# A change to a kernel

A Trainium2 kernel in raw Bass. Each change is traced through the code before it is run; then its result is given, and at the end why.

## The inputs

From the reference program:

~~~python
D_MODEL = 1024
BATCH = 1
SEQ = 512
DEPTH = 1
C_CONV = 512
CONV_WIDTH = 31
RW_HEADS = 8
RW_HEAD_DIM = 64
RW_WIDTH = RW_HEADS * RW_HEAD_DIM
LORA_W = 32
LORA_A = 32
LORA_G = 96
N_BRANCH = 2
PK_HEADS = 8
PK_DIM = 256
PK_HALF = PK_DIM // 2
N_KEYS = 128
N_EXPERTS = N_KEYS * N_KEYS
PK_TOPK = 16
EXPERT_BLOCK = 128
NORM_EPS = 1e-6
LN_EPS = 1e-5
GN_EPS = 64e-5
COL_CONV = 2 * C_CONV
COL_RKV = 3 * RW_WIDTH
COL_LORA = LORA_W + LORA_A + LORA_G
COL_GATE = N_BRANCH * D_MODEL
D_IN = COL_CONV + COL_RKV + COL_LORA + COL_GATE
kernel_name = 'hybrid_conv_rwkv7_peer_block'
_drawn_inputs = setup_inputs
def setup_inputs(seed: int = 0) -> dict:
    key = jax.random.key(seed)
    ks = jax.random.split(key, 40)
    f32 = jnp.float32
    L = DEPTH
    def nrm(k, shape, std):
        return jax.random.normal(k, shape, f32) * std
    def ones_noise(k, shape, base=1.0):
        return base + 0.05 * jax.random.normal(k, shape, f32)
    return {
        'x': jax.random.normal(ks[0], (BATCH, SEQ, D_MODEL), f32),
        'norm_mix_g': ones_noise(ks[1], (L, D_MODEL)),
        'w_in': nrm(ks[2], (L, D_MODEL, D_IN), D_MODEL ** -0.5),
        'conv_dw': nrm(ks[3], (L, CONV_WIDTH, C_CONV), CONV_WIDTH ** -0.5),
        'conv_dw_b': nrm(ks[4], (L, C_CONV), 0.02),
        'conv_ln_g': ones_noise(ks[5], (L, C_CONV)),
        'conv_ln_b': nrm(ks[6], (L, C_CONV), 0.02),
        'conv_pw': nrm(ks[7], (L, C_CONV, D_MODEL), C_CONV ** -0.5),
        'conv_pw_b': nrm(ks[8], (L, D_MODEL), 0.02),
        'rw_mu': jax.random.uniform(ks[9], (L, COL_RKV + COL_LORA), f32),
        'rw_w0': jax.random.uniform(ks[10], (L, RW_WIDTH), f32, -5.0, -1.0),
        'rw_w2': nrm(ks[11], (L, LORA_W, RW_WIDTH), 0.3 * LORA_W ** -0.5),
        'rw_a0': nrm(ks[12], (L, RW_WIDTH), 0.1),
        'rw_a2': nrm(ks[13], (L, LORA_A, RW_WIDTH), LORA_A ** -0.5),
        'rw_g2': nrm(ks[14], (L, LORA_G, RW_WIDTH), LORA_G ** -0.5),
        'rw_k_k': ones_noise(ks[15], (L, RW_WIDTH), 0.85),
        'rw_k_a': ones_noise(ks[16], (L, RW_WIDTH)),
        'rw_r_k': nrm(ks[17], (L, RW_HEADS, RW_HEAD_DIM), 0.1),
        'rw_gn_g': ones_noise(ks[18], (L, RW_WIDTH)),
        'rw_gn_b': nrm(ks[19], (L, RW_WIDTH), 0.02),
        'rw_w_o': nrm(ks[20], (L, RW_WIDTH, D_MODEL), RW_WIDTH ** -0.5),
        'w_out': nrm(ks[21], (L, D_MODEL, D_MODEL), D_MODEL ** -0.5),
        'norm_ffn_g': ones_noise(ks[22], (L, D_MODEL)),
        'peer_wq': nrm(ks[23], (L, D_MODEL, PK_HEADS * PK_DIM), D_MODEL ** -0.5),
        'peer_keys': nrm(ks[24], (L, PK_HEADS, 2, N_KEYS, PK_HALF), PK_HALF ** -0.5),
        'peer_u': nrm(ks[25], (L, N_EXPERTS, D_MODEL), D_MODEL ** -0.5),
        'peer_v': nrm(ks[26], (L, N_EXPERTS, D_MODEL), 0.25),
        'norm_f_g': ones_noise(ks[27], (D_MODEL,)),
    }
def setup_inputs(seed=0):
    import zlib
    import numpy as np
    out = dict(_drawn_inputs(seed))
    spreads = {}
    factors = {'conv_dw_b': 3.136,
     'conv_ln_b': 4.842,
     'conv_pw_b': 3.677,
     'rw_w2': 5.589,
     'rw_a0': 3.529,
     'rw_k_k': 12.095,
     'rw_gn_g': 3.119,
     'rw_gn_b': 15.329,
     'conv_ln_g': 3.101,
     'norm_ffn_g': 3.207}
    for name, (base, spread) in spreads.items():
        noise = np.random.default_rng([zlib.crc32(name.encode()), seed]).standard_normal(out[name].shape)
        drawn = base * np.exp(spread * noise) if base else spread * noise
        out[name] = __import__('jax').numpy.asarray(drawn.astype(out[name].dtype))
    for name, factor in factors.items():
        out[name] = (out[name] * factor).astype(out[name].dtype)
    return out
~~~

## The kernel

This version passes the check below. Parts that the changes do not touch are left out, as marked.

~~~python
from contextlib import ExitStack
import numpy as np
import concourse.bass as bass
from concourse import mybir
F32 = mybir.dt.float32
F32R = mybir.dt.float32r
U32 = mybir.dt.uint32
U16 = mybir.dt.uint16
ALU = mybir.AluOpType
ACT = mybir.ActivationFunctionType
AX = mybir.AxisListType
P = 128
D, T = 1024, 512
DC = D // P
CB = 512 // P
TAPS = 31
HEADS, HD = 8, 64
CHUNK = 64
TT = T // P
LW, LA, LG = 32, 32, 96
PKH, TOPK, NK = 8, 16, 128
NORM_EPS, LN_EPS, GN_EPS = 1e-6, 1e-5, 64e-5
C_ID, C_M1024, C_M512, C_HEAD1, C_CENTER, C_IOTA = range(6)
# ... lines 24 to 34 left out
NVEC = _o
W_CONV, W_GATE, W_P, W_OUT, W_Q = 12, 20, 36, 44, 52
NW = 68
WRAW, WSPL = 4, 2
# ... lines 39 to 41 left out
PRE = 2
NG = NK // G
DT = TT - 1
# ... lines 45 to 51 left out
SR = 8
# ... lines 53 to 56 left out
def build(nc, xT, consts, smalls, sels, reset, vecs, wlora, wall, w2a2, g2, keysT, uT, u_tab, v_tab, gfrow,
          w_dram, g_dram, gate_dram, y):
    def at(name, kb, shape, dt=F32):
        return nc.alloc_sbuf_tensor_at(name, shape, dt, offset=16512 + int(kb * KB))
# ... lines 61 to 64 left out
    omu = at("omu", 5.6875, [P, 14])
    rst = at("rst", 6, [P, T])
    vec = at("vec", 8, [P, NVEC])
# ... lines 68 to 72 left out
    lwa = at("lwa", 68, [LW + LA, T])
    lgs = at("lgs", 70, [LG, T])
    glu = at("glu", 72, [P, CB, TAPS - 1 + T])
    knorm = at("knorm", 80.5, [P, TT, HEADS])
    pend = at("pend", 80.625, [P, TT, CB, 2])
# ... lines 78 to 84 stand in the diff
    xin = at("xin", 159, [P, DC, T])
    hH = at("hH", 93, [P, DC, T], F32R)
    hL = at("hL", 109, [P, DC, T], F32R)
    wH = at("wH", 141, [P, WSPL, DC, P], F32R)
    wL = at("wL", 149, [P, WSPL, DC, P], F32R)
    wlo = at("wlo", 125, [P, DC, LW + LA + LG])
    wloH = at("wloH", 130.25, [P, DC, LW + LA + LG], F32R)
    wloL = at("wloL", 135.5, [P, DC, LW + LA + LG], F32R)
    sq = at("sq", 191, [P, DC, T])
    root4 = at("root4", 80.90625, [P, TT])
    rs = at("rs", 179, [P, T])
# ... lines 96 to 192 left out
    def C(i):
        return cst[:, i, :]
    def vc(name, i=0, n=1, rows=P):
        o = VOFF[name] + i
        return vec[0:rows, o:o + n]
# ... lines 198 to 211 left out
    def tile(t):
        return slice(t * P, (t + 1) * P)
# ... lines 214 to 234 left out
    with ExitStack() as ctx:
        def sem(name):
            return ctx.enter_context(nc.semaphore(name))
        units = [ctx.enter_context(nc.psum_tensor(f"unit{i}", [P, 2, 512], F32)) for i in range(4)]
        bank = [units[i // 2][:, i % 2, :] for i in range(8)]
        filled = [sem(f"bank{i}_filled") for i in range(8)]
        taken = [sem(f"bank{i}_taken") for i in range(8)]
        turn = {}
        fills, takes = [0] * 8, [0] * 8
        s_cst, s_lora, s_small, s_keys = (sem(n) for n in
# ... lines 245 to 250 stand in the diff
        wloh_ready, wlol_ready = sem("wloh_ready"), sem("wlol_ready")
        dve_order, pool_order = sem("dve_order"), sem("pool_order")
        h_new, h_high, h_split = sem("h_new"), sem("h_high"), sem("h_split")
        sq_ready = sem("sq_ready")
        xg_high, xg_split = sem("xg_high"), sem("xg_split")
        zero_ready, idle_ready = sem("zero_ready"), sem("idle_ready")
        lerp_part, lora_part, lora_ready = (sem(n) for n in [
            "lerp_part", "lora_part", "lora_ready"])
# ... lines 259 to 298 left out
        def wait_filled(eng, name):
            eng.wait_ge(filled[turn[name][0]], turn[name][1])
        def wait_taken(eng, name):
            eng.wait_ge(taken[turn[name][0]], turn[name][2])
        def fill_sem(name):
            return filled[turn[name][0]]
        def take_sem(name):
            return taken[turn[name][0]]
        def ps(name):
            return bank[turn[name][0]]
# ... lines 309 to 311 left out
        def _(pe):
            def begin(name, b):
# ... lines 314 to 318 left out
                return bank[b]
# ... lines 320 to 334 left out
            def mm(out, lhsT, rhs, start=True, stop=True):
                return pe.matmul(out, lhsT, rhs, start=start, stop=stop, skip_group_check=True)
            def mm3(out, lH, lL, rH, rL, first, last):
                mm(out, lH, rH, first, False)
                mm(out, lH, rL, False, False)
                return mm(out, lL, rH, False, last)
            def high_then_low(o, n, xH, xL, k0, k1, parts=None):
                for k in range(k0, k1):
                    if k == 0:
                        pe.wait_ge(wh_ready, n + 1)
                    if k == 2 * DC:
                        pe.wait_ge(wl_ready, n + 1)
                    c = k // 2 if k < 2 * DC else k - 2 * DC
                    if parts is not None and k < 2 * DC and k % 2 == 0:
# ... lines 349 to 355 stand in the diff
                high_then_low(o, n, xH, xL, 0, 3 * DC, parts).then_inc(fill_sem(name), 1)
            def mean_square(name, b, total, nth):
                o = begin(name, b)
                pe.wait_ge(sum_grown, (nth + 1) * DC)
# ... lines 360 to 366 stand in the diff
                piece(n, 0, 12)
            def second_half(n):
                piece(n, 12, 3 * DC)
            def whole(n):
                first_half(n)
                second_half(n)
            def idle(count, n):
                for _ in range(count):
# ... lines 375 to 399 stand in the diff
            def key_norms():
                u = begin_unit("knorm")
                pe.wait_ge(kk_squared, CB)
                for t in range(TT):
                    for i in range(CB):
                        last = mm(u[:, 0, t * HEADS:(t + 1) * HEADS], sqk[:, i, tile(t)], sel[:, i, :],
                                  t == 0 and i == 0, t == TT - 1 and i == CB - 1)
                last.then_inc(fill_sem("knorm"), 1)
            def to_channels(o, col):
                for i in range(CB):
                    for q in range(2):
                        hd = q * CB + i
                        last = mm(o[half(q), i * P:(i + 1) * P], col[:, hd:hd + 1].broadcast_to([P, HD]), C(C_ID))
                return last
            def low_rank(t):
                u = begin_unit(f"zw{t}", f"za{t}")
                for i in range(CB):
                    cols = slice(i * P, (i + 1) * P)
                    last_w = mm(u[:, 0, cols], w2a2_s[0:LW, cols], lwa[0:LW, tile(t)])
                    last_a = mm(u[:, 1, cols], w2a2_s[LW:LW + LA, cols], lwa[LW:LW + LA, tile(t)])
                last_w.then_inc(fill_sem(f"zw{t}"), 1)
                last_a.then_inc(fill_sem(f"za{t}"), 1)
# ... lines 422 to 425 left out
            def products(t, which):
# ... lines 427 to 431 left out
                for k, (name, l, r) in enumerate(names):
                    for i in range(CB):
                        cols = slice(256 * k + HD * i, 256 * k + HD * i + HD)
                        for q, p in ((0, 0), (1, 1), (0, 1), (1, 0)):
                            last = mm(u[half(p), q, cols], f[l][half(q), i, half(p)], f[r][half(q), i, half(p)])
# ... lines 437 to 460 left out
            def blocks_of(u, k, hp, to, l, l_at, r, r_at):
                i, o, s = to[hp]
                assert l_at[hp][1] == r_at[hp][1] == i
                cols = slice(256 * k + HD * (s % 4), 256 * k + HD * (s % 4) + HD)
# ... lines 465 to 576 left out
            def centre(t):
                u = begin_unit(f"gc{t}")
                wait_taken(pe, f"SR{t}")
                mm(u[:, 0, :], C(C_CENTER), yt[:, :, tile(t)]).then_inc(fill_sem(f"gc{t}"), 1)
# ... lines 581 to 752 left out
            pe.wait_ge(h_split, 2 * DC)
            for k in range(2):
                o = begin(f"ht{k}", 6 + k)
                for c in range(DC // 2):
                    src = slice(c * P, (c + 1) * P)
# ... lines 758 to 800 left out
            with pe.Fori(0, WI) as i:
                for j in range(4):
                    for b in range(4):
# ... lines 804 to 807 left out
                        o = bank[6 + b % 2]
                        for k in range(4):
                            last = mm(o[:, k * P:(k + 1) * P], oh2[:, b, k, :], rh[:, b, k, :])
# ... lines 811 to 813 left out
            for t in range(DT):
                for c in range(DC):
                    last = mm(acc[t][:, c // 4, (c % 4) * P:(c % 4 + 1) * P], x1[:, c, tile(t)], C(C_ID),
# ... lines 817 to 819 left out
            def unit(q, g, final=False):
                pe.wait_ge(al_ready, G * q + g + 3)
                wait_low(pe, q, g)
                for t in range(DT):
                    for l, r in ((aH, vH), (aH, vL), (aL, vH)):
                        for k in range(2):
                            last = mm(acc[t][:, k, :], l[:, g, tile(t)], r[:, g, k * 512:(k + 1) * 512], False, final)
# ... lines 827 to 835 left out
            scores(NPRE, 0)
            scores(NPRE + 1, 1)
            with pe.Fori(0, NG // 2 - 1) as i:
                group(2 * i, True)
                group(2 * i + 1, True)
            group(NG - 2, True)
# ... lines 842 to 852 stand in the diff
            sp.dma_start(sml[:, :, :], smalls).then_inc(s_cst, 16)
            sp.dma_start(sel[:, :, :], sels).then_inc(s_cst, 16)
            sp.dma_start(rst[:, :], reset).then_inc(s_cst, 16)
            for s in range(2, WRAW):
                sp.dma_start(wraw[:, s, :, :], wall[s]).then_inc(w_loaded[s], 16)
# ... lines 858 to 864 left out
            def load_u(row, slot):
                src = uT[row] if isinstance(row, int) else uT[bass.ds(row, 1)].rearrange("o p c n -> p (o c) n")
                sp.dma_start(uraw[:, slot, :, :], src).then_inc(u_loaded[slot], 16)
# ... lines 868 to 876 left out
            def store_g(n, s):
                sp.wait_ge(gelu_ready, n + 3)
                dst = g_dram[n] if isinstance(n, int) else g_dram[bass.ds(n, 1)].rearrange("n p t -> p (n t)")
                sp.dma_start(dst, ge[:, s, :]).then_inc(g_stored[s], 16)
# ... lines 881 to 937 left out
            outs = [(t, cols) for t in (DT, *range(DT)) for cols in parts(t)]
            for n, (t, cols) in enumerate(outs):
                sp.wait_ge(y_ready, n + 1)
                sp.dma_start(y[t, :, cols], yo[:, t, cols]).then_inc(y_stored, 16)
            sp.wait_ge(y_stored, 16 * len(outs))
        @block.scalar
        def _(act):
            def fn(out, in_, f, **kw):
                return act.activation(out, in_, f, **kw)
            def root(out, name, k):
                return fn(out, ps(name)[:, :], ACT.Sqrt, bias=vc("eps", k))
# ... lines 949 to 954 left out
            def split_h(n):
# ... lines 956 to 958 left out
                if n >= WSPL:
                    wait_filled(act, wjob(n - WSPL))
                fn(wH[:, n % WSPL, :, :], wraw[:, n % WRAW, :, :], ACT.Copy).then_inc(wh_ready, 1)
            act.wait_ge(zero_ready, 1)
            fn(root4[:, 0:1], glu[:, 0, 0:1], ACT.Sqrt)
            for c in range(DC):
# ... lines 965 to 983 stand in the diff
            fn(lgs[:, :], lgs[:, :], ACT.Sigmoid).then_inc(lora_ready, 1)
            def decay_and_a(t):
                if t:
                    act.wait_ge(feats_ready, t)
                for name, dst, col in (("zw", ld, "w0"), ("za", aa, "a0")):
                    wait_filled(act, f"{name}{t}")
                    for i in range(CB):
                        last = fn(dst[:, i, :], pu(f"{name}{t}")[:, name == "za", i * P:(i + 1) * P], ACT.Sigmoid,
                                  bias=vc(col, i))
                    last.then_inc(take_sem(f"{name}{t}"), 1)
                for i in range(CB):
                    fn(kn[:, i, :], k_in[:, i, tile(t)], ACT.Copy, scale=vc("kk", i))
                wait_taken(act, f"za{t}")
                for i in range(CB):
                    last = fn(k2[:, i, :], aa[:, i, :], ACT.Identity, scale=vc("ka", i), bias=omka[:, i:i + 1])
                last.then_inc(affine_ready, 1)
            def r_scaled(t):
                if t:
                    wait_filled(act, f"rk{t - 1}")
                for i in range(CB):
                    last = fn(pk[:, i, :], r_in[:, i, tile(t)], ACT.Copy, scale=vc("rk", i))
                last.then_inc(rr_ready, 1)
            def exps(t):
                act.wait_ge(cum_ready, t + 1)
                fn(em[:, :, :], cum[:, :, :], ACT.Exp, scale=DECAY)
# ... lines 1009 to 1017 stand in the diff
                        wait_taken(act, f"w{i}")
                        fn(sqk[:, i, :], k_in[:, i, :], ACT.Square, scale=vc("kk", i)).then_inc(kk_squared, 1)
                elif n == 5:
                    wait_taken(act, "knorm")
                    fn(knorm[:, :, :], knorm[:, :, :], ACT.Sqrt).then_inc(kk_root, 1)
# ... lines 1023 to 1029 left out
            def after_fill(n):
                wait_filled(act, f"w{n}")
                if n >= W_GATE:
# ... lines 1033 to 1035 left out
                    fn(gst[:, k % 2, :], ps(f"w{n}")[:, :], ACT.Sigmoid).then_inc(take_sem(f"w{n}"), 1)
                elif n % 2 == 0:
                    if n > W_CONV:
                        wait_taken(act, f"w{n - 1}")
                    fn(sgb[:, :], ps(f"w{n}")[:, :], ACT.Sigmoid).then_inc(take_sem(f"w{n}"), 1)
                split_h(n + 2)
            def token_copies(t):
                s = t % 2
                for k, (name, dst) in enumerate((("nktT", nm[s][:, :, 0:HD]), ("vT", v_tok[s][:, :, :]),
                                                 ("beT", bm[s][:, :, 0:HD]), ("keT", ke_tok[s][:, :, :]))):
                    wait_filled(act, f"{name}{t}")
                    fn(heads(dst), pu(f"{name}{t}")[:, k % 2, :].rearrange("p (c q n) -> p q c n", q=2, n=HD),
                       ACT.Copy).then_inc(take_sem(f"{name}{t}"), 1)
            def value_copies(a, b):
                for k, t in enumerate((a, b)):
                    wait_filled(act, f"MV{t}")
                    fn(nm[t % 2][:, :, HD:], pu(f"MV{t}")[:, k, :].rearrange("p (c n) -> p c n", n=HD),
                       ACT.Copy).then_inc(take_sem(f"MV{t}"), 1)
            def inverse_copies(lv, a, b):
                for i, t in enumerate((a, b)):
                    for k, (name, dst) in enumerate((("N", nn), ("NT", nt))):
# ... lines 1057 to 1059 left out
                        cols = 256 * (i if lv in (0, 4) else k)
                        fn(dst[t % 2][:, :, :].rearrange("p (q c) n -> p q (c n)", q=2),
                           pu(f"{name}{lv}_{t}")[:, :, cols:cols + 256], ACT.Copy).then_inc(
                               take_sem(f"{name}{lv}_{t}"), 1)
            def solved_copy(t):
                wait_filled(act, f"WS{t}")
                fn(ws[t % 2][:, :, :].rearrange("p a b -> p (a b)"), pu(f"WS{t}")[:, :, :].rearrange("p a b -> p (a b)"),
                   ACT.Copy).then_inc(take_sem(f"WS{t}"), 1)
            def input_copies(t):
                wait_filled(act, f"Y{t}")
                fn(bst[t % 2][:, :, :, :].rearrange("p a b c -> p a (b c)"), pu(f"B{t}")[:, :, 0:256],
                   ACT.Copy).then_inc(take_sem(f"B{t}"), 1)
                wait_taken(act, f"rk{t}")
                fn(by_chunk(yt, t), pu(f"Y{t}")[:, :, 256:].rearrange("p q (c n) -> p q c n", n=CHUNK),
                   ACT.Copy).then_inc(take_sem(f"Y{t}"), 1)
# ... lines 1075 to 1079 left out
            def centred(t):
# ... lines 1081 to 1083 left out
                src = pu(f"gc{t}")[:, 0, :].rearrange("p (c n) -> p c n", n=P)
                fn(gsq[:, :, :], src, ACT.Square).then_inc(ysq_ready, 1)
                fn(yt[:, :, tile(t)], src, ACT.Copy).then_inc(take_sem(f"gc{t}"), 1)
            def group_root(t):
                wait_filled(act, f"gv{t}")
                fn(gdev[:, t, :], pu(f"gv{t}")[:, 0, 0:HEADS], ACT.Sqrt, bias=vc("eps", 2), scale=1.0 / HD).then_inc(
                    take_sem(f"gv{t}"), 1)
            def o_split(t):
                wait_taken(act, f"gg{t}")
                fn(oH[:, :, tile(t)], yt[:, :, tile(t)], ACT.Copy).then_inc(o_high, 1)
# ... lines 1094 to 1161 left out
            fn(cdev[:, :], pu("cvar")[:, 0, 0:TT], ACT.Sqrt, bias=vc("eps", 1)).then_inc(take_sem("cvar"), 1)
# ... lines 1163 to 1166 left out
            for i in range(CB):
# ... lines 1168 to 1171 left out
                fn(csig[:, i, :], cy[:, i, :], ACT.Sigmoid, scale=vc("lng", i), bias=vc("lnb", i)).then_inc(cy_act, 1)
                fn(cy[:, i, :], cy[:, i, :], ACT.Identity, scale=vc("lng", i), bias=vc("lnb", i)).then_inc(cy_act, 1)
            o_split(2)
            after_fill(33)
            for i in range(CB):
                act.wait_ge(cy_swish, i + 1)
                fn(cyH[:, i, :], cy[:, i, :], ACT.Copy).then_inc(cy_high, 1)
# ... lines 1179 to 1181 left out
            for d in range(DC):
# ... lines 1183 to 1185 left out
                fn(mixH[:, d, :], mm_[:, d % 2, :], ACT.Copy).then_inc(mix_high, 1)
            for d in range(DC):
# ... lines 1188 to 1190 left out
                fn(xgH[:, d, :], x1[:, d, :], ACT.Copy, scale=vc("gffn", d)).then_inc(xg_high, 1)
# ... lines 1192 to 1194 left out
            fn(identr[:, :], C(C_ID), ACT.Copy).then_inc(ident_ready, 1)
            for m in range(2 * PKH):
# ... lines 1197 to 1199 left out
                fn(qt[:, m % 2, :], ps(f"q{m}")[:, :], ACT.Copy).then_inc(take_sem(f"q{m}"), 1)
# ... lines 1201 to 1204 left out
                elif 2 <= m < DC + 2:
                    act.wait_ge(h_new, DC + m - 1)
                    fn(h2H[:, m - 2, :], h2f[:, m - 2, :], ACT.Copy).then_inc(h_high, 1)
                if m == 2 * PKH - 2:
                    act.wait_ge(wl_ready, NW)
                    act.wait_ge(u_loaded[0], 16)
                    fn(uH[:, 0, :, :], uraw[:, 0, :, :], ACT.Copy).then_inc(uh_ready, 1)
            wait_filled(act, "rt")
            fn(rtok[:, :], ps("rt")[:, 0:TT], ACT.Copy).then_inc(take_sem("rt"), 1)
            for name, dst in (("ht", h2T), ("xs", accs)):
                for k in range(2):
                    wait_filled(act, f"{name}{k}")
                    fn(dst[:, k * 512:(k + 1) * 512], ps(f"{name}{k}")[:, :], ACT.Copy).then_inc(
                        take_sem(f"{name}{k}"), 1)
            def u_high(n, lap, slot):
# ... lines 1220 to 1222 left out
                fn(uH[:, slot % 2, :, :], uraw[:, slot, :, :], ACT.Copy).then_inc(uh_ready, 1)
            def gelu(n, s):
                act.wait_ge(scores_done, n + 1)
                fn(ge[:, s, :], bank[4 + s][:, 0:TD], ACT.Gelu).then_inc(gelu_ready, 1)
# ... lines 1227 to 1243 left out
            def across_copy(j, name):
                wait_filled(act, name)
                fn(et[:, j, :], ps(name)[:, 0:TD], ACT.Copy).then_inc(take_sem(name), 1)
# ... lines 1247 to 1262 left out
            def w_batches(i, j):
                for b in range(4):
                    act.wait_ge(wmm_done, 4 + 16 * i + 4 * j + b + 1)
                    o = 4 * (4 * (j % 2) + b)
                    fn(wst[:, j // 2, :, o:o + 4].rearrange("p e t -> p t e"),
                       bank[6 + b % 2][:, :].rearrange("p (t e) -> p t e", t=4), ACT.Copy).then_inc(wst_ready, 1)
# ... lines 1269 to 1280 left out
            def a_high(q, g):
                act.wait_ge(act_ready, G * q + g + 1 + G)
                act.wait_ge(unit_done, G * q + g + 1)
                fn(aH[:, g, :], af[:, g % 2, :], ACT.Copy).then_inc(ah_ready, 1)
            def v_high(q, g):
                act.wait_ge(v_loaded[g], 16 * q + 16)
                act.wait_ge(unit_done, G * q + g + 1)
                fn(vH[:, g, :], vraw[:, g, :], ACT.Copy).then_inc(vh_ready, 1)
# ... lines 1289 to 1319 left out
            def square_sum(n, t, src):
                if n:
                    act.wait_ge(squared, n)
                fn(sqj[:, :], src, ACT.Square, accum_out=ssq[:, t:t + 1]).then_inc(squared, 1)
                act.wait_ge(squared, n + 1)
                fn(rsf[:, t:t + 1], ssq[:, t:t + 1], ACT.Sqrt, bias=vc("eps", 0), scale=1.0 / D).then_inc(rooted, 1)
# ... lines 1326 to 1331 left out
        def _(dve):
# ... lines 1333 to 1339 left out
            tt, tsc, stt = dve.tensor_tensor, dve.tensor_scalar, dve.scalar_tensor_tensor
            def split_l(n):
                if n >= NW:
                    return
                dve.wait_ge(wh_ready, n + 1)
                if n == 2:
                    dve.wait_ge(wl_ready, n)
                tt(wL[:, n % WSPL, :, :], wraw[:, n % WRAW, :, :], wH[:, n % WSPL, :, :], ALU.subtract).then_inc(
                    wl_ready, 1)
            dve.memset(zeros[:, :], 0.0).then_inc(idle_ready, 1)
            dve.memset(glu[:, :, 0:TAPS - 1], 0.0).then_inc(zero_ready, 1)
            def grow_sum(nth, total, sqt, c):
                dve.wait_ge(sq_ready, nth * DC + c + 1)
                if c:
                    dve.wait_ge(sum_grown, nth * DC + c)
                    tt(total[:, :], total[:, :], sqt[:, c % 2, :], ALU.add).then_inc(sum_grown, 1)
                else:
                    dve.tensor_copy(total[:, :], sqt[:, 0, :]).then_inc(sum_grown, 1)
            dve.wait_ge(sq_ready, 2)
            tt(rs[:, :], sq[:, 0, :], sq[:, 1, :], ALU.add).then_inc(sum_grown, 2)
            for c in range(2, DC):
# ... lines 1361 to 1371 stand in the diff
                    stt(h[:, c, :], xin[:, c, :], vc("gmix", c), bank[3][:, :], ALU.mult, ALU.mult).then_inc(h_new, 1)
# ... lines 1373 to 1386 stand in the diff
                    dve.wait_ge(exps_ready, t)
                tick(dve.tensor_tensor_scan(flat(cum[:, :, :]), rst[:, :], flat(ld[:, :, :]), 0.0, ALU.mult, ALU.add))
                after()
                tt(ld[:, :, :], cum[:, :, :], ld[:, :, :], ALU.subtract).then_inc(cum_ready, 1)
                dve.wait_ge(affine_ready, t + 1)
                tick(tt(k2[:, :, :], k_in[:, :, tile(t)], k2[:, :, :], ALU.mult))
            def key_unit(t):
                dve.wait_ge(affine_ready, t + 1)
                wait_filled(dve, f"knb{t}")
                stt(flat(kn[:, :, :]), flat(kn[:, :, :]), -1.0, pu(f"knb{t}")[:, 0, :], ALU.mult, ALU.mult).then_inc(
                    take_sem(f"knb{t}"), 1)
            def features_b(t, beside=None):
# ... lines 1399 to 1402 left out
                b_ = tick(stt(flat(bh[:, :, :]), flat(kn[:, :, :]), -1.0, flat(aa[:, :, :]), ALU.mult, ALU.mult))
# ... lines 1404 to 1415 left out
                ends = pend[:, t].unsqueeze(3).broadcast_to([P, CB, 2, CHUNK])
# ... lines 1417 to 1419 left out
                after(b_)
                tick(tt(chunks(be), chunks(bh), ends, ALU.mult))
                dve.wait_ge(rk_ready, t + 1)
                tt(r_in[:, :, tile(t)], r_in[:, :, tile(t)], ep[:, :, :], ALU.mult).then_inc(feats_ready, 1)
            def flat(a):
# ... lines 1425 to 1431 stand in the diff
                    tsc(flat(knorm[:, :, :]), pu("knorm")[:, 0, 0:TT * HEADS], 1e-24, None, ALU.max).then_inc(
                        take_sem("knorm"), 1)
                elif n == 5:
                    dve.wait_ge(kk_root, 1)
                    dve.reciprocal(flat(knorm[:, :, :]), flat(knorm[:, :, :])).then_inc(knorm_ready, 1)
# ... lines 1437 to 1445 left out
            def taps(k):
                for i, j in tap_order[done_taps[0]:done_taps[0] + k]:
                    done_taps[0] += 1
                    if j == 0:
                        wait_taken(dve, f"w{W_CONV + 2 * i + 1}")
                        ins = tsc(cy[:, i, :], glu[:, i, 0:T], vc("dw", i * TAPS), vc("dwb", i), ALU.mult, ALU.add)
                    else:
                        after(last_tap[i])
                        ins = stt(cy[:, i, :], glu[:, i, j:j + T], vc("dw", i * TAPS + j), cy[:, i, :],
                                  ALU.mult, ALU.add)
# ... lines 1456 to 1459 left out
            def after_fill(n):
                if n < W_GATE and n % 2:
# ... lines 1462 to 1464 left out
                    tt(glu[:, i, TAPS - 1:], ps(f"w{n}")[:, :], sgb[:, :], ALU.mult).then_inc(take_sem(f"w{n}"), 1)
                split_l(n + 2)
            def part(name, k):
                return pu(name)[:, :, 256 * k:256 * k + 256].rearrange("p q (c n) -> p q c n", n=HD)
            def masks(t, which):
                s = t % 2
                if which == 0:
                    wait_filled(dve, f"MT{t}")
                    tt(heads(nn[s][:, :, :]), part(f"M{t}", 0), small(S_E1), ALU.mult).then_inc(take_sem(f"M{t}"), 1)
                    tt(heads(lt[s][:, :, :]), part(f"MT{t}", 1), small(S_STRICT), ALU.mult).then_inc(
# ... lines 1475 to 1482 left out
                elif which == 2:
                    wait_filled(dve, f"rb{t}")
                    for k, (name, dst, m) in enumerate((("ak", mak[s][:, :, :], S_STRICT),
                                                        ("rb", bm[s][:, :, HD:], S_INCL))):
                        tt(heads(dst), part(f"{name}{t}", k), small(m), ALU.mult).then_inc(take_sem(f"{name}{t}"), 1)
                else:
                    wait_filled(dve, f"rk{t}")
                    tt(heads(mrk[s][:, :, :]), part(f"rq{t}", 0), small(S_INCL), ALU.mult).then_inc(
# ... lines 1491 to 1506 left out
            def transfers(t, mark):
                src = pu(f"at{t}")[:, :, :].rearrange("p q (c n) -> p q c n", n=P)
                wait_filled(dve, f"rt{t}")
                after(mark)
                tt(trans[t % 2][:, :, :, :], src[:, :, :, 0:HD], trans[t % 2][:, :, :, :], ALU.add).then_inc(
                    take_sem(f"at{t}"), 1)
                tt(by_chunk(r_in, t), src[:, :, :, HD:], by_chunk(r_in, t), ALU.add).then_inc(take_sem(f"rt{t}"), 1)
            def chained(c):
# ... lines 1515 to 1519 left out
                tt(flat(state[(c + 1) % 4][:, :, :]), pu(f"CH{c}")[:, 0, 0:256], flat(bst[t % 2][:, p, :, :]),
                   ALU.add).then_inc(take_sem(f"CH{c}"), 1)
            def state_added(t):
                wait_filled(dve, f"SR{t}")
                wait_taken(dve, f"Y{t}")
                if t:
                    dst, src = yt[:, :, tile(t)], pu(f"SR{t}")[:, 0, :].rearrange("p (c n) -> p c n", n=P)
                else:
                    dst = yt[:, :, CHUNK:P]
                    src = pu(f"SR{t}")[:, 0, :].rearrange("p (c n) -> p c n", n=P)[:, :, CHUNK:]
                tt(dst, src, dst, ALU.add).then_inc(take_sem(f"SR{t}"), 1)
            def group_inverse(t):
                wait_taken(dve, f"gv{t}")
                dve.reciprocal(gdev[:, t, :], gdev[:, t, :]).then_inc(gdev_ready, 1)
# ... lines 1534 to 1547 left out
            def o_low(t):
                dve.wait_ge(o_high, t + 1)
                tt(oL[:, :, tile(t)], yt[:, :, tile(t)], oH[:, :, tile(t)], ALU.subtract).then_inc(o_ready, 1)
# ... lines 1551 to 1645 left out
            dve.reciprocal(cdev[:, :], cdev[:, :]).then_inc(cdev_ready, 1)
# ... lines 1647 to 1665 left out
            for i in range(CB):
                dve.wait_ge(cy_high, i + 1)
                tt(cyL[:, i, :], cy[:, i, :], cyH[:, i, :], ALU.subtract).then_inc(cy_ready, 1)
# ... lines 1669 to 1671 left out
            def mix_low(d):
                dve.wait_ge(mix_high, d + 1)
                tt(mixL[:, d, :], mm_[:, d % 2, :], mixH[:, d, :], ALU.subtract).then_inc(mix_ready, 1)
            for d in range(DC):
# ... lines 1676 to 1679 left out
                stt(ma[:, :], ps(f"pw{d}")[:, :], vc("pwb", d), sga[:, d % 2, :], ALU.add, ALU.mult).then_inc(
                    take_sem(f"pw{d}"), 1)
                wait_filled(dve, f"wo{d}")
                tt(mb[:, :], ps(f"wo{d}")[:, :], sgw[:, d % 2, :], ALU.mult).then_inc(take_sem(f"wo{d}"), 1)
# ... lines 1684 to 1687 left out
                tt(mm_[:, d % 2, :], ma[:, :], mb[:, :], ALU.add).then_inc(mixed, 1)
                split_l(W_P + d + 2)
                mix_low(d)
            for d in range(DC):
                dve.wait_ge(xr_loaded, 16)
                wait_filled(dve, f"wout{d}")
                tt(x1[:, d, :], ps(f"wout{d}")[:, :], x1[:, d, :], ALU.add).then_inc(take_sem(f"wout{d}"), 1)
# ... lines 1695 to 1697 left out
                stt(xgL[:, d, :], x1[:, d, :], vc("gffn", d), xgH[:, d, :], ALU.mult, ALU.subtract).then_inc(xg_split, 1)
# ... lines 1699 to 1706 left out
            for m in range(2 * PKH):
                if m < DC:
                    stt(h2f[:, m, :], x1[:, m, :], vc("gffn", m), rs2[:, :], ALU.mult, ALU.mult).then_inc(h_new, 1)
# ... lines 1710 to 1732 left out
            def gates_below_best():
                tick(dve.tensor_copy(gsum[:, :, :], best[:, :, :, 0]))
                after()
                tt(rows, rows, bc(flat_sum, TOPK), ALU.subtract).then_inc(best_sub, 1)
# ... lines 1737 to 1744 left out
            dve.wait_ge(h_split, 2 * DC)
# ... lines 1746 to 1792 left out
            stt(idx[:, :], ee[:, DT, 0, :], float(NK), ee[:, DT, 1, :], ALU.mult, ALU.add).then_inc(idx_ready, 1)
            def u_low(n, slot):
                dve.wait_ge(uh_ready, n + 1)
                tt(uL[:, slot % 2, :, :], uraw[:, slot, :, :], uH[:, slot % 2, :, :], ALU.subtract).then_inc(
                    ul_ready, 1)
            wait_filled(dve, "e1T")
            dve.tensor_copy(et[:, 0, :], ps("e1T")[:, 0:TD]).then_inc(take_sem("e1T"), 1)
# ... lines 1800 to 1816 left out
            def weigh(i, par, g):
# ... lines 1818 to 1823 left out
                src = gl[:, par, g, :] if g < PRE else ge[:, g - PRE, :]
                tt(af[:, g % 2, :].rearrange("p (b t) -> p b t", t=T_W), src.rearrange("p (b t) -> p b t", t=T_W),
                   wg[:, par, :, g, :], ALU.mult).then_inc(act_ready, 1)
            def a_low(q, g):
                dve.wait_ge(ah_ready, G * q + g + 1)
                tt(aL[:, g, :], af[:, g % 2, :], aH[:, g, :], ALU.subtract).then_inc(al_ready, 1)
            def v_low(q, g):
# ... lines 1831 to 1833 left out
                tt(vL[:, g, :], vraw[:, g, :], vH[:, g, :], ALU.subtract).then_inc(vl_dve, 1)
# ... lines 1835 to 1898 left out
            for n, t in enumerate((DT, *range(DT))):
# ... lines 1900 to 1902 left out
                src = accs[:, :] if t == DT else acc[t][:, :, :].rearrange("p a b -> p (a b)")
# ... lines 1904 to 2024 left out
def kernel(x, norm_mix_g, w_in, conv_dw, conv_dw_b, conv_ln_g, conv_ln_b, conv_pw, conv_pw_b,
# ... lines 2026 to 2048 left out
    mu = np.asarray(rw_mu)[0]
    mu_krv = np.concatenate([mu[512 * "rkv".index(name):][:512] for name in KRV])
    dw = np.asarray(conv_dw)[0].reshape(TAPS, CB, P).transpose(2, 1, 0).reshape(P, CB * TAPS)
    cols = {"gmix": columns(norm_mix_g[0]), "dw": dw, "dwb": columns(conv_dw_b[0]), "lng": columns(conv_ln_g[0]),
# ... lines 2053 to 2081 left out
    args["g_dram"] = nc.dram_tensor("g_dram", (NPRE, P, TD), F32, kind="Internal").ap()
# ... lines 2083 to 2087 left out
~~~

## The check

Each version is built for the chip and then run in the instruction-level simulator with its race detector on. The run must end, and the outputs must be finite and agree with the reference within bounds. A version can fail by a data race, a semaphore race, a deadlock, NaN or inf, wrong values, a read of memory that it has not written, or a refusal by the build. The simulator fills memory that was never written with NaN and refuses most reads of bytes that still belong to an earlier tile.

## Change 1, to the kernel above

~~~diff
--- before.py
+++ after.py
@@ -78,7 +78,10 @@
     gdev = at("gdev", 80.75, [P, TT, HEADS])
     cdev = at("cdev", 80.875, [P, TT])
     cy = at("cy", 81, [P, CB, T])
-    zeros = at("zeros", 81, [P, T])
+    zeros = at("zeros", 175, [P, T])
+    x0H = [at(f"x0H{i}", o, [P, CB, T], F32R) for i, o in enumerate((44, 60))]
+    x0L = [at(f"x0L{i}", o, [P, CB, T], F32R) for i, o in enumerate((81, 181))]
+    scaled = [at(f"scaled{i}", 191 + 2 * i, [P, T]) for i in range(3)]
     w2a2_s = at("w2a2_s", 89, [LW + LA, 512])
     g2_s = at("g2_s", 91, [LG, 512])
     x1 = at("x1", 191, [P, DC, T])
@@ -245,6 +248,8 @@
                                           ["cst_loaded", "lora_loaded", "small_loaded", "keys_loaded"])
         s_x = [sem(f"x{i}_loaded") for i in range(4)]
         s_first, inverse4, rs_spread = sem("first_loaded"), sem("inverse4"), sem("rs_spread")
+        s_vec, x0_high, x0_split, scaled_ready = (sem(n) for n in ["vec_loaded", "x0_high", "x0_split", "scaled_ready"])
+        factor_kept = sem("factor_kept")
         sum_grown = sem("sum_grown")
         w_loaded = [sem(f"w{i}_loaded") for i in range(WRAW)]
         wh_ready, wl_ready = sem("wh_ready"), sem("wl_ready")
@@ -349,7 +354,8 @@
                         pe.wait_ge(parts, c + 1)
                     w = wH if k < 2 * DC else wL
                     x = xL if k < 2 * DC and k % 2 else xH
-                    last = mm(o[:, :], w[:, n % WSPL, c, :], x[:, c, :], k == 0, k == 3 * DC - 1)
+                    x = x[c // CB][:, c % CB, :] if isinstance(x, list) else x[:, c, :]
+                    last = mm(o[:, :], w[:, n % WSPL, c, :], x, k == 0, k == 3 * DC - 1)
                 return last
             def project(name, b, n, xH, xL, parts=None):
                 o = begin(name, b)
@@ -360,7 +366,8 @@
                 mm(o[:, :], C(C_M1024), total[:, :]).then_inc(filled[b], 1)
             def piece(n, k0, k1):
                 o = begin(f"w{n}", 6 + n % 2) if k0 == 0 else bank[6 + n % 2]
-                last = high_then_low(o, n, hH, hL, k0, k1)
+                xH, xL = (hH, hL) if n else (x0H, x0L)
+                last = high_then_low(o, n, xH, xL, k0, k1, h_split if n == 1 else None)
                 if k1 == 3 * DC:
                     last.then_inc(fill_sem(f"w{n}"), 1)
             def first_half(n):
@@ -375,25 +382,31 @@
                     mm(bank[7][:, 0:n], zeros[:, 0:P], zeros[:, 0:n])
             pe.wait_ge(idle_ready, 1)
             idle(8, T)
-            pe.wait_ge(s_first, 32)
+            pe.wait_ge(s_first, 16)
             o = begin("ms1", 0)
             pe.wait_ge(sum_grown, DC)
             for t in range(TT):
                 last = mm(o[:, t:t + 1], rs[:, tile(t)], C(C_M1024)[:, 0:1], t == 0, t == TT - 1)
             last.then_inc(fill_sem("ms1"), 1)
-            idle(1, 256)
-            pe.wait_ge(inverse4, 1)
-            for t in range(TT):
-                last = mm(bank[3][:, tile(t)], root4[:, t:t + 1].broadcast_to([P, P]), C(C_ID))
-            last.then_inc(rs_spread, 1)
-            idle(3, T)
-            pe.wait_ge(wlol_ready, 1)
             lora = [(begin(name, b)[0:n, :], slice(lo, lo + n))
                     for name, b, lo, n in (("lora_a", 1, 0, LW + LA), ("lora_b", 2, LW + LA, LG))]
             for c in range(DC):
-                pe.wait_ge(h_split, c + 1)
-                last_a, last_b = [mm3(o, wloH[:, c, cols], wloL[:, c, cols], hH[:, c, :], hL[:, c, :],
-                                      c == 0, c == DC - 1) for o, cols in lora]
+                if c == 3:
+                    pe.wait_ge(inverse4, 1)
+                    for b in (3, 4):
+                        for t in range(TT):
+                            last = mm(bank[b][:, tile(t)], root4[:, t:t + 1].broadcast_to([P, P]), C(C_ID))
+                        last.then_inc(rs_spread, 1)
+                if c == 0:
+                    pe.wait_ge(wloh_ready, 1)
+                pe.wait_ge(x0_split, c + 1)
+                for o, cols in lora:
+                    for x in (x0H, x0L):
+                        mm(o, wloH[:, c, cols], x[c // CB][:, c % CB, :], c == 0 and x is x0H, False)
+            pe.wait_ge(wlol_ready, 1)
+            for c in range(DC):
+                last_a, last_b = [mm(o, wloL[:, c, cols], x0H[c // CB][:, c % CB, :], False, c == DC - 1)
+                                  for o, cols in lora]
             last_a.then_inc(fill_sem("lora_a"), 1)
             last_b.then_inc(fill_sem("lora_b"), 1)
             pe.wait_ge(s_cst, 48)
@@ -842,11 +855,11 @@
             group(NG - 1, False)
         @block.sync
         def _(sp):
+            sp.dma_start(vec[:, :], vecs).then_inc(s_vec, 16)
             for i in range(4):
                 part = slice(2 * i, 2 * i + 2)
                 sp.dma_start(xin[:, part, :], xT[:, part, :]).then_inc(s_x[i], 16)
             sp.dma_start(cst[:, :, :], consts).then_inc(s_first, 16)
-            sp.dma_start(vec[:, :], vecs).then_inc(s_first, 16)
             sp.dma_start(wlo[:, :, :], wlora).then_inc(s_lora, 16)
             for s in range(2):
                 sp.dma_start(wraw[:, s, :, :], wall[s]).then_inc(w_loaded[s], 16)
@@ -965,19 +978,29 @@
                 if c % 2 == 0:
                     act.wait_ge(s_x[c // 2], 16)
                 fn(sq[:, c, :], xin[:, c, :], ACT.Square).then_inc(sq_ready, 1)
+            def x0_high_of(c):
+                fn(x0H[c // CB][:, c % CB, :], xin[:, c, :], ACT.Copy, scale=vc("gmix", c)).then_inc(x0_high, 1)
+            act.wait_ge(s_vec, 16)
+            for c in range(3):
+                x0_high_of(c)
             act.wait_ge(s_lora, 16)
             fn(wloH[:, :, :], wlo[:, :, :], ACT.Copy).then_inc(wloh_ready, 1)
+            for c in range(3, 5):
+                x0_high_of(c)
             wait_filled(act, "ms1")
-            act.wait_ge(s_first, 32)
             fn(root4[:, :], ps("ms1")[:, 0:TT], ACT.Sqrt, bias=vc("eps", 0)).then_inc(take_sem("ms1"), 1)
+            for c in range(5, DC):
+                x0_high_of(c)
             split_h(0)
             split_h(1)
+            act.wait_ge(rs_spread, 2)
+            fn(rs[:, :], bank[4][:, :], ACT.Copy).then_inc(factor_kept, 1)
             for c in range(DC):
                 act.wait_ge(h_new, c + 1)
                 fn(hH[:, c, :], h[:, c, :], ACT.Copy).then_inc(h_high, 1)
             for name, dst, n, col in (("lora_a", lwa, LW + LA, 12), ("lora_b", lgs, LG, 13)):
-                wait_filled(act, name)
-                fn(dst[0:n, :], ps(name)[0:n, :], ACT.Copy, scale=omu[0:n, col:col + 1]).then_inc(lora_part, 1)
+                act.wait_ge(scaled_ready, col - 11)
+                fn(dst[0:n, :], scaled[col - 12][0:n, :], ACT.Copy, scale=omu[0:n, col:col + 1]).then_inc(lora_part, 1)
             wait_taken(act, "lora_a")
             fn(lwa[0:LW, :], lwa[0:LW, :], ACT.Tanh).then_inc(lora_ready, 1)
             wait_taken(act, "lora_b")
@@ -1009,9 +1032,13 @@
                 fn(ep[:, :, :], cum[:, :, :], ACT.Exp, scale=-DECAY)
                 fn(ld[:, :, :], ld[:, :, :], ACT.Exp, scale=-DECAY).then_inc(exps_ready, 1)
             for n in range(W_CONV):
-                wait_filled(act, f"w{n}")
+                if n:
+                    wait_filled(act, f"w{n}")
+                else:
+                    act.wait_ge(scaled_ready, 3)
                 dst = {"k": k_in, "r": r_in, "v": v_in}[KRV[n // CB]]
-                fn(dst[:, n % CB, :], ps(f"w{n}")[:, :], ACT.Copy, scale=omu[:, n:n + 1]).then_inc(lerp_part, 1)
+                src = ps(f"w{n}")[:, :] if n else scaled[2][:, :]
+                fn(dst[:, n % CB, :], src, ACT.Copy, scale=omu[:, n:n + 1]).then_inc(lerp_part, 1)
                 split_h(n + 2)
                 if n == 3:
                     for i in range(CB):
@@ -1361,11 +1388,16 @@
                 dve.wait_ge(sq_ready, c + 1)
                 dve.wait_ge(sum_grown, c)
                 tt(rs[:, :], rs[:, :], sq[:, c, :], ALU.add).then_inc(sum_grown, 1)
-            dve.wait_ge(s_first, 32)
+            dve.wait_ge(s_vec, 16)
             tick(tsc(omka[:, :], vc("ka", 0, CB), -1.0, 1.0, ALU.mult, ALU.add))
             tick(tsc(omu[:, :], vc("mu", 0, 14), -1.0, 1.0, ALU.mult, ALU.add))
-            wait_taken(dve, "ms1")
-            dve.reciprocal(root4[:, :], root4[:, :]).then_inc(inverse4, 1)
+            for c in range(DC):
+                if c == 4:
+                    wait_taken(dve, "ms1")
+                    dve.reciprocal(root4[:, :], root4[:, :]).then_inc(inverse4, 1)
+                dve.wait_ge(x0_high, c + 1)
+                stt(x0L[c // CB][:, c % CB, :], xin[:, c, :], vc("gmix", c), x0H[c // CB][:, c % CB, :],
+                    ALU.mult, ALU.subtract).then_inc(x0_split, 1)
             dve.wait_ge(rs_spread, 1)
             for c in range(DC + 1):
                 if c < DC:
@@ -1373,14 +1405,22 @@
                 if c:
                     dve.wait_ge(h_high, c)
                     tt(hL[:, c - 1, :], h[:, c - 1, :], hH[:, c - 1, :], ALU.subtract).then_inc(h_split, 1)
-            for n in range(2):
-                split_l(n)
+                if c == 4:
+                    split_l(0)
+            split_l(1)
             dve.wait_ge(s_cst, 48)
-            def lerp(name, dst, n, mu, part, nth, done):
+            def lerp(name, dst, n, mu, part, nth, done, src=None):
                 dve.wait_ge(part, nth)
-                stt(dst[:, 1:], ps(name)[0:n, 0:T - 1], mu, dst[:, 1:], ALU.mult, ALU.add).then_inc(done, 1)
-            lerp("lora_a", lwa[0:LW + LA, :], LW + LA, vc("mua", 0, 1, LW + LA), lora_part, 1, take_sem("lora_a"))
-            lerp("lora_b", lgs[0:LG, :], LG, vc("mub", 0, 1, LG), lora_part, 2, take_sem("lora_b"))
+                src = ps(name) if src is None else src
+                stt(dst[:, 1:], src[0:n, 0:T - 1], mu, dst[:, 1:], ALU.mult, ALU.add).then_inc(done, 1)
+            def by_factor(k, name, n):
+                wait_filled(dve, name)
+                dve.wait_ge(factor_kept, 1)
+                tt(scaled[k][0:n, :], ps(name)[0:n, :], rs[0:n, :], ALU.mult).then_inc(scaled_ready, 1)
+            by_factor(0, "lora_a", LW + LA)
+            by_factor(1, "lora_b", LG)
+            lerp("lora_a", lwa[0:LW + LA, :], LW + LA, vc("mua", 0, 1, LW + LA), lora_part, 1, take_sem("lora_a"), scaled[0])
+            lerp("lora_b", lgs[0:LG, :], LG, vc("mub", 0, 1, LG), lora_part, 2, take_sem("lora_b"), scaled[1])
             def features_a(t):
                 wait_taken(dve, f"zw{t}")
                 if t:
@@ -1425,7 +1465,10 @@
                 return a.rearrange("p a b -> p (a b)")
             for n in range(W_CONV):
                 dst = {"k": k_in, "r": r_in, "v": v_in}[KRV[n // CB]]
-                lerp(f"w{n}", dst[:, n % CB, :], P, vc("mu", n), lerp_part, n + 1, take_sem(f"w{n}"))
+                if n == 0:
+                    by_factor(2, "w0", P)
+                lerp(f"w{n}", dst[:, n % CB, :], P, vc("mu", n), lerp_part, n + 1, take_sem(f"w{n}"),
+                     None if n else scaled[2])
                 split_l(n + 2)
                 if n == 4:
                     wait_filled(dve, "knorm")
~~~

### Trace

1. Hunks in order.
- Allocations: `zeros` moves 81→175 KiB; new `x0H` (44, 60), `x0L` (81, 181), each [P,4,512] F32R = 8 KiB; `scaled[0..2]` at 191, 193, 195, 2 KiB each.
- New semaphores `s_vec`, `x0_high`, `x0_split`, `scaled_ready`, `factor_kept`.
- `high_then_low` accepts lists; `piece(0)` uses x0H/x0L, `piece(1)` waits on `h_split`.
- PE head: `s_first` 16; factor spread into banks 3 and 4; lora matmuls on x0H/x0L in banks 1, 2.
- SP: `vec` loads first on `s_vec`.
- ACT: x0H writes, copy bank 4→`rs`, lora and w0 copies read `scaled`.
- DVE: x0L writes, reciprocal at c==4, `split_l(0)` at c==4, `by_factor`, `lerp` with `src`.

2. Layout. `xin` 159–175, `zeros` 175–177, `rs` 179–181, `x0L[1]` 181–189, `sq` 191–207, `scaled` 191–197 over `sq`. `x0L[0]` 81–89 lies over `cy`, ending at `w2a2_s` 89. `x0H[1]` 60–68 ends at `lwa` 68. No other overlap among the printed head buffers. The addresses of `h`, `wraw`, `k_in`, `r_in`, `v_in`, `ld`, `aa` are left out, so 44–52, 60–68, 175–177 and 181–189 cannot be tested against them.

3. Does `scaled` overwrite `sq` under a reader? Readers of `sq` are the DVE adds; the last increments `sum_grown` to 8. PE waits `sum_grown >= DC`, later fills lora_a, and `by_factor(0)` waits that fill. ACT's Square writes precede through `sq_ready`. The chain holds.

4. DMA semaphores. `s_first` now has one DMA, 16; PE waits 16 before reading `C(C_M1024)` and `C(C_ID)`. `s_vec` has one DMA; ACT and DVE both wait 16 before `vc("gmix")`, `vc("eps")`, `vc("ka")`. ACT's reads of `xin` follow its own `s_x` waits. DVE's x0L reads of `xin` follow `x0_high`. Each semaphore has a single increment source.

5. Cycle check across the head. ACT: x0_high 1,2,3; wloH; x0_high 4,5; wait ms1 filled; root4; x0_high 6,7,8. PE fills ms1 after `sum_grown` 8 only. DVE: c=0..3 need x0_high 1..4; c=4 waits ms1 taken, increments `inverse4`, then needs x0_high 5. PE c=0..2 needs x0_split 1..3; c=3 needs `inverse4`, which needs ACT's root4, which needs ms1 only. c=7 needs x0_split 8 from x0_high 8. ACT `split_h(0)`, `split_h(1)` have n < WSPL, with no bank wait. `rs_spread` 2 arrives at PE c=3. No cycle here.

6. Who increments `wlol_ready`? No printed DVE line does, before or after the change; the writer of `wloL` is left out. Previously PE waited for it before the lora matmuls without any `h_split`, so it did not depend on later PE work. PE now waits later, a weaker demand.

7. `rs` rewritten from bank 4. Earlier readers: the ms1 matmuls, complete before the ms1 fill, which ACT waited on. Earlier writers: DVE adds, ordered by `sum_grown`→ms1→ACT. The copy waits `rs_spread >= 2`, incremented by the last bank 4 matmul; the Trainium skill, TensorE: Matmul & The Clock Gate, states matmuls complete in program order, so both counts 1 and 2 are well defined. DVE reads bank 3 after count 1 while PE writes bank 4: different banks. ACT reads bank 4, DVE bank 3: no collision. `by_factor` reads `rs` after `factor_kept`.

8. Who next writes bank 4, and is ACT's read ordered before it? The read increments no `taken[4]`. The next printed PE use is `begin_unit("knorm")` or `low_rank`, units left out. Those follow `kk_squared`, an ACT increment after w3, or the lora results; ACT's `hH` copies, `h_high`, `h_split` and PE's `piece(1)` wait all come after the copy, and `by_factor` waits `factor_kept` before `scaled_ready`, which ACT's w0 copy needs before `wait_taken(act, "w0")`. Any bank-4 write after `kk_squared` is ordered through that chain. Bank 3's DVE readers end before `h_split` 8, which `piece(1)` waits for at c=7.

9. PSUM flags. Spread matmuls use start=True per tile and never accumulate; they sit in banks 3, 4, so lora groups in banks 1 (64 rows) and 2 (96 rows) keep their bits. Lora: start only at c==0 with x0H; terms H·H, H·L, L·H all present, stop at c==7. Index `x[c // 4][:, c % 4]`: c=0→[0][0], c=5→[1][1], c=7→[1][3].

10. `piece(0)`: no `parts`, but the lora loop waited x0_split 8, and x0_split follows x0_high. k=0 waits `wh_ready` 1, k=16 `wl_ready` 1. `split_l(0)` now at DVE c==4 needs `wh_ready` 1, issued by ACT before its `rs_spread` wait. `piece(1)`: k=0,2,…,14 wait `h_split` 1..8 and cover hH and hL; k=16 waits `wl_ready` 2 from `split_l(1)`. Later pieces follow in program order. Does idle in bank 7 clash with w1? PE order settles it. If PE interleaves halves of w0 and w1, `h_split` depends only on `rs_spread` and ACT; nothing waits back on w0.

11. Counts on `scaled_ready`: all DVE, 1 (lora_a), 2 (lora_b), 3 (w0). ACT waits col−11 = 1, 2, then 3. `omu` is written on DVE many instructions earlier and reaches ACT through `h_new`; in the passing version ACT's read had the same path via `h_new`, and DVE's intermediate waits are unchanged in kind. `lerp` reads `scaled[k]` after `lora_part`/`lerp_part`, which follows ACT's wait on `scaled_ready`, so the same-engine read is semaphore-ordered. The take of banks 1, 2, 6 comes from `lerp`, after the `by_factor` PSUM read by that same chain. ACT no longer reads those banks for these names, so no two-engine read. `by_factor(1)` waits lora_b before `lerp` lora_a: PE fills both without needing a take. `split_h(2)` after w0 waits `wait_filled(act, w0)` itself, keeping the wH slot safe.

12. Operands. `tt(scaled, psum, rs)`: one PSUM input, partitions from 0. F32R output from ACT Copy with scale and from `stt` matches `xgH`/`xgL` dtype use; offsets are element aligned. Arithmetic: W·(x·g) times the per-token factor equals W·h, as the factor is constant along the contraction; the shifted lerp reads already scaled columns.

13. Later reuse. `cy` over `x0L[0]` is first written after `wait_taken(w13)`, long after w0 filled. If `k_in` overlaps x0H, its first write waits `scaled_ready` 3, after w0. `lwa` is disjoint. `x1` over `scaled` is much later. A DMA or GpSimd write into 44–68, 175–177 or 181–189 may be left out, as the addresses of `wraw` and `h` are; `h` writes at `rs_spread` 1 could collide with x0L[1] or `zeros` only if placed there.

14. Weighing. No printed line shows a race, cycle or wrong term. The riskiest new access is ACT's read of bank 4 into `rs`, closed by `act.wait_ge(rs_spread, 2)` before and `factor_kept` after. The remaining risk is aliasing with unprinted allocations. The forecast is a pass.

Verdict before the run: it passes the check (chance of passing: 66 in 100).

### Result

The version passed the check. It also gave the right result on a Trainium2 chip.

## Why change 1 passed

A near version failed with a data race:

~~~text
PsumBankConflict: PSUM bank conflict (core 0): Activation READ(unit1) and the earlier DVE READ(unit1) both use PSUM bank 3, partitions 0-31, and nothing orders them: the earlier instruction is DVE instruction #22 and engine Activation is only synchronized with DVE instructions through #16.
[cut]
~~~

From that version to this one:

~~~diff
--- before.py
+++ after.py
@@ -394,7 +394,8 @@
                 if c == 3:
                     pe.wait_ge(inverse4, 1)
-                    for t in range(TT):
-                        last = mm(bank[3][:, tile(t)], root4[:, t:t + 1].broadcast_to([P, P]), C(C_ID))
-                    last.then_inc(rs_spread, 1)
+                    for b in (3, 4):
+                        for t in range(TT):
+                            last = mm(bank[b][:, tile(t)], root4[:, t:t + 1].broadcast_to([P, P]), C(C_ID))
+                        last.then_inc(rs_spread, 1)
                 if c == 0:
                     pe.wait_ge(wloh_ready, 1)
@@ -993,6 +994,6 @@
             split_h(0)
             split_h(1)
-            act.wait_ge(rs_spread, 1)
-            fn(rs[:, :], bank[3][:, :], ACT.Copy).then_inc(factor_kept, 1)
+            act.wait_ge(rs_spread, 2)
+            fn(rs[:, :], bank[4][:, :], ACT.Copy).then_inc(factor_kept, 1)
             for c in range(DC):
                 act.wait_ge(h_new, c + 1)
~~~

The change needs the per-token factor twice. DVE reads it from PSUM to form `h`, in `stt(h[:, c, :], xin[:, c, :], vc("gmix", c), bank[3][:, :], ...)`. ACT copies it into `rs` for `by_factor`.

In the near version both engines waited for `rs_spread` at 1 and both read `bank[3]`. DVE's first two reads of bank 3 wait for no `factor_kept` or `h_high`, and ACT's copy waits for no `h_new`, so nothing ordered them. The message names that pair: an Activation READ and an earlier DVE READ of `unit1`, bank 3 (`units[3 // 2]`). The DVE instruction is likely one of the `h` products.

The rule is in the Trainium skill, PSUM — Partial Sum Buffer: two engines on one bank and quadrant at once collide, reads against reads included, and colliding readers mostly get wrong data. Message and page agree.

This version spreads the factor twice with `for b in (3, 4)`, and ACT copies `bank[4]`, so each bank has one reading engine. `act.wait_ge(rs_spread, 2)` places the copy after the last bank 4 matmul. DVE's wait for 1 is met by the last bank 3 matmul, since matmuls complete in program order, and PE's bank 4 writes then overlap reads of a different bank. The earlier kernel had no ACT read of bank 3 in its printed head, so DVE was the only reader.

The trace in hindsight. Step 7 decided it: "ACT reads bank 4, DVE bank 3: no collision", together with the wait for `rs_spread` at 2.

Steps 2, 6, 8 and 13 rested on left-out lines: the addresses of `h`, `wraw` and `k_in`, the writer of `wloL`, and the banks behind `begin_unit`. Step 11's order for `omu` rested on the earlier version's path.

The pass with the race detector on settles these for the checker: the aliasing at 44–52, 60–68, 175–177 and 181–189, the next write of bank 4, and the `omu` read. The chip run gave the right result.

To carry over. When a change adds a second engine reading a PSUM result, check that it reads its own bank or quadrant, or is ordered against the first reader, as by a semaphore; a shared wait on the producer does not order two readers, and reads of one bank and quadrant collide too.
